# A change to a kernel

A Trainium2 kernel in raw Bass for eight cores. Each change is traced through the code before it is run; then its result is given, and at the end why.

## The inputs

From the reference program:

~~~python
D_MODEL = 1024
BATCH = 8
SEQ = 2048
DEPTH = 2
DEC_BATCH = 128
DEC_SEQ = 1
PAST_LEN = 8192
N_A_LAYERS = DEPTH // 2
N_B_LAYERS = DEPTH - N_A_LAYERS
CHUNK = 128
A_WIDTH = 2 * D_MODEL
A_GROUPS = 8
A_GROUP_DIM = A_WIDTH // A_GROUPS
HEAD_DIM = 64
N_HEADS = D_MODEL // HEAD_DIM
N_KV_HEADS = 4
GQA_GROUP = N_HEADS // N_KV_HEADS
WINDOW = 128
Q_BLOCK = 128
ROT_DIM = HEAD_DIM // 4
ROPE_THETA = 500000.0
EPS = 1e-5
BUF_LEN = min(WINDOW, PAST_LEN)
def setup_inputs(seed: int = 0) -> dict:
    key = jax.random.key(seed)
    ks = jax.random.split(key, 20)
    f32 = jnp.float32
    nrm = lambda k, shape, scale: jax.random.normal(k, shape, f32) * scale
    return {
        'x_prompt': nrm(ks[0], (BATCH, SEQ, D_MODEL), 1.0),
        'x_sample': nrm(ks[1], (DEC_BATCH, DEC_SEQ, D_MODEL), 1.0),
        'cache_k': nrm(ks[2], (DEC_BATCH, BUF_LEN, N_KV_HEADS, HEAD_DIM), 1.0),
        'cache_v': nrm(ks[3], (DEC_BATCH, BUF_LEN, N_KV_HEADS, HEAD_DIM), 1.0),
        'norm_a': 1.0 + nrm(ks[4], (N_A_LAYERS, D_MODEL), 0.1),
        'w_in_a': nrm(ks[5], (N_A_LAYERS, D_MODEL, 3 * A_WIDTH), D_MODEL ** -0.5),
        'v_norm_a': 1.0 + nrm(ks[6], (N_A_LAYERS, A_WIDTH), 0.1),
        'w_s_a': nrm(ks[7], (N_A_LAYERS, A_GROUPS, CHUNK, CHUNK), CHUNK ** -0.5),
        'b_s_a': 1.0 + nrm(ks[8], (N_A_LAYERS, A_GROUPS, CHUNK), 0.1),
        'w_out_a': nrm(ks[9], (N_A_LAYERS, A_WIDTH, D_MODEL), A_WIDTH ** -0.5),
        'kv_norm': 1.0 + nrm(ks[10], (D_MODEL,), 0.1),
        'w_kv': nrm(ks[11], (D_MODEL, 2 * N_KV_HEADS * HEAD_DIM), D_MODEL ** -0.5),
        'norm_b': 1.0 + nrm(ks[12], (N_B_LAYERS, D_MODEL), 0.1),
        'w_in_b': nrm(ks[13], (N_B_LAYERS, D_MODEL, 2 * N_HEADS * HEAD_DIM), D_MODEL ** -0.5),
        'sinks_b': nrm(ks[14], (N_B_LAYERS, N_HEADS), 1.0),
        'w_out_b': nrm(ks[15], (N_B_LAYERS, N_HEADS * HEAD_DIM, D_MODEL), (N_HEADS * HEAD_DIM) ** -0.5),
        'final_norm': 1.0 + nrm(ks[16], (D_MODEL,), 0.1),
    }
~~~

## The kernel

This version passes the check below. Parts that the changes do not touch are left out, as marked.

~~~python
import contextlib
import numpy as np
import concourse.bass as bass
import concourse.mybir as mybir
from concourse.bass_utils import run_bass_kernel_spmd
F32 = mybir.dt.float32
BF16 = mybir.dt.bfloat16
AF = mybir.ActivationFunctionType
ALU = mybir.AluOpType
AX = mybir.AxisListType
NCORES = 8
D = 1024
SEQ = 2048
NT = SEQ // 128
NS = 16
AW = 2048
EPS = 1e-5
NEG = -1.0e30
LN2 = 0.6931471805599453
class Region:
    def __init__(self, lo, hi):
        self.lo = lo
        self.hi = hi
    def take(self, n):
        at = self.lo
        self.lo += -(-n // 32) * 32
        assert self.lo <= self.hi, (self.lo, self.hi)
        return at
    def split(self, n):
        at = self.take(n)
        return Region(at, at + n)
class Count:
    def __init__(self, sem):
        self.sem = sem
        self.n = 0
    def up(self, ins):
        ins.then_inc(self.sem, 1)
        self.n += 1
        return self.n
def n_x(blk, c):
    return c + 1 if blk == 0 else 5 + (blk - 1) * 4 + c + 1
def n_v(blk, cb, c):
    return cb * 5 + c + 1 if blk == 0 else 20 + (blk - 1) * 16 + cb * 4 + c + 1
n_h = n_x
def n_cc(blk, cc):
    return blk * 16 + cc + 1
def n_z(blk, cc):
    return cc + 1 if blk == 0 else 17 + (blk - 1) * 16 + cc + 1
def n_o(blk, c, db):
    return 2 * c + db + 1 if blk == 0 else 10 + (blk - 1) * 8 + 2 * c + db + 1
def n_b(t):
    return 1 if t == 0 else 2 if t == NT else t + 2
def n_th(t, j):
    return 2 * (n_b(t) - 1) + j + 1
def y_n(t):
    return t + 1
SAMPLE_AT = {1: "tS", 2: "kS0", 3: "kS1", 4: "kS2", 5: "kS3", 6: "sS", 7: "pT", 8: "pm", 9: "oS", 10: "out0", 11: "out1"}
def build_program():
    nc = bass.Bass("TRN2", target_bir_lowering=False)
    V, S, G, P, SP = nc.vector, nc.scalar, nc.gpsimd, nc.tensor, nc.sync
    def din(name, shape):
        return nc.dram_tensor(name, list(shape), F32, kind="ExternalInput").ap()
    def dout(name, shape):
        return nc.dram_tensor(name, list(shape), F32, kind="ExternalOutput").ap()
# ... lines 65 to 95 left out
    nav = dout("nav", [NS, AW])
    h1s = nc.dram_tensor("h1s", [SEQ + 128, D], F32).ap()
    hTs = nc.dram_tensor("hTs", [NT, 128, D], BF16).ap()
    es = contextlib.ExitStack()
    with es:
        base = -(-nc.sbuf_base // 64) * 64
        top = nc.sbuf_top - 64
        es.enter_context(nc.sbuf_tensor("arena", [128, (nc.sbuf_top - base) // 128 * 32], F32))
        def sem(name):
            return es.enter_context(nc.semaphore(name))
        def sb(name, shape, dt, rg):
            n = 4 if dt == F32 else 2
            for s in shape[1:]:
                n *= s
            return nc.alloc_sbuf_tensor_at("sb_" + name, list(shape), dt, offset=rg.take(n))
        rg = Region(base, top)
        rc = rg.split(1408)
        WA = [None] * 12
# ... lines 114 to 117 left out
        bk = [es.enter_context(nc.psum_tensor(f"ps_bk{i}", [128, 512], F32)) for i in range(8)]
        bkT = [b[:].bitcast(BF16).rearrange("p (k t) -> p k t", k=8) for b in bk]
        identb = sb("identb", [128, 128], BF16, rc)
# ... lines 121 to 128 left out
        ssvs = sb("ssvs", [128, 4], F32, rc)
        sv4 = sb("sv4", [128, 4], F32, rc)
        rsv4 = sb("rsv4", [128, 4], F32, rc)
        ssv1 = sb("ssv1", [128, 1], F32, rc)
        tmv = sb("tmv", [128, 1], F32, rc)
        rsv = sb("rsv", [128, 1], F32, rc)
# ... lines 135 to 137 left out
        mhalf = sb("mhalf", [128, 4], F32, rc)
        hTsm = sb("hTsm", [128, 8, NS], BF16, rc)
        ra = Region(rg.lo, top)
        WO = [sb(f"WO{i}", [128, 16, 512], BF16, ra) for i in range(2)]
        wsTm = sb("wsTm", [128, 8, 128], BF16, ra)
        cmask = sb("cmask", [128, 128], BF16, ra)
        btile = sb("btile", [128, 8, 128], BF16, ra)
        bs0 = sb("bs0", [128, 8], F32, ra)
        w00 = sb("w00", [128, 8], F32, ra)
# ... lines 147 to 153 left out
        wsss = sb("wsss", [128, 8, NS], BF16, ra)
# ... lines 155 to 165 left out
        gvrow = wo1f[:, 0:AW]
        vf32 = wo1f[:, AW:2 * AW]
        WB = [WA[4], WA[5], WA[6], WA[7], WA[0]]
        WOB = [WA[8], WA[1]]
# ... lines 170 to 234 left out
        sSb = pD[:, 0:258].rearrange("p (a k) -> p a k", a=2)
        d_ident, d_ga, d_xss, d_gvrow, d_nav = (sem(n) for n in ("d_ident", "d_ga", "d_xss", "d_gvrow", "d_nav"))
        d_small = sem("d_small")
        d_xs = [sem(f"d_xs{i}") for i in range(2)]
        d_x0 = [sem(f"d_x0{i}") for i in range(4)]
        d_wa = [sem(f"d_wa{i}") for i in range(12)]
        d_wo = [sem(f"d_wo{i}") for i in range(2)]
        d_mix = sem("d_mix")
        d_hs = [sem(f"d_hs{i}") for i in range(2)]
        d_h1 = [sem(f"d_h1_{i}") for i in range(2)]
        d_h1s = sem("d_h1s")
        d_hTst = sem("d_hTst")
        d_hTb = [sem(f"d_hTb{i}") for i in range(3)]
# ... lines 248 to 254 left out
        pe_x, pe_v, pe_g, pe_u, pe_gs, pe_z, pe_o = (sem("pe_" + n) for n in ("x", "v", "g", "u", "gs", "z", "o"))
        act_sq, act_xn = sem("act_sq"), sem("act_xn")
        act_vsq, act_silu, act_vf = sem("act_vsq"), sem("act_silu"), sem("act_vf")
        pool_xm, pool_xr, pool_rv = sem("pool_xm"), sem("pool_xr"), sem("pool_rv")
        dve_xT, dve_v, dve_sv, dve_svm, dve_wss, dve_cm = (
            sem("dve_" + n) for n in ("xT", "v", "sv", "svm", "wss", "cm"))
        dve_y1, dve_zz, dve_h, dve_smp, dve_yTs, dve_nav = (sem("dve_" + n) for n in ("y1", "zz", "h", "smp", "yTs", "nav"))
# ... lines 262 to 276 left out
        w_in_v = w_in_a.rearrange("(k p) c -> p k c", p=128)
        w_out_v = w_out_a.rearrange("(k p) c -> p k c", p=128)
# ... lines 279 to 281 left out
        def sp_program():
            SP.dma_start(out=x0[0][:], in_=xp[0:128, :]).then_inc(d_x0[0], 16)
            SP.dma_start(out=gaT[:], in_=gaT_d[:, :]).then_inc(d_ga, 16)
            SP.dma_start(out=x0[1][:], in_=xp[128:256, :]).then_inc(d_x0[1], 16)
            SP.dma_start(out=x0[2], in_=xp[256:384, :]).then_inc(d_x0[2], 16)
            SP.dma_start(out=x0[3], in_=xp[384:512, :]).then_inc(d_x0[3], 16)
            SP.dma_start(out=hsA[0][0:NS, :], in_=xsm[:, :]).then_inc(d_xss, 16)
            SP.dma_start(out=gvrow[0:NS, :], in_=gv_row.partition_broadcast(NS)).then_inc(d_gvrow, 16)
            SP.dma_start(out=gvT[:], in_=gvT_d[:, :]).then_inc(d_small, 16)
            SP.dma_start(out=bs0[:], in_=bs0_d.partition_broadcast(128)).then_inc(d_small, 16)
            SP.dma_start(out=w00[:], in_=w00_d.partition_broadcast(128)).then_inc(d_small, 16)
            SP.dma_start(out=gkvT[:], in_=gkvT_d[:, :]).then_inc(d_small, 16)
            SP.dma_start(out=gbT[:], in_=gbT_d[:, :]).then_inc(d_small, 16)
            def store_hT(blk, c):
                SP.wait_ge(dve_hT, n_h(blk, c))
                SP.dma_start(out=hTs[blk * 4 + c], in_=wss[c][:].rearrange("p k t -> p (k t)")).then_inc(d_hTst, 16)
            for blk in range(4):
                if blk > 0:
                    store_hT(blk - 1, 2)
                    store_hT(blk - 1, 3)
                if blk == 0:
                    SP.wait_ge(dve_nav, 1)
                    SP.dma_start(out=nav[:, :], in_=vf32[0:NS, :]).then_inc(d_nav, 16)
                if blk < 3:
                    for c in range(2):
                        r0 = ((blk + 1) * 4 + c) * 128
                        SP.wait_ge(act_xn, n_x(blk, 2 + c))
                        SP.dma_start(out=xs[c][:], in_=xp[r0:r0 + 128, :]).then_inc(d_xs[c], 16)
                for c in range(2):
                    r0 = (blk * 4 + c) * 128
                    if blk == 0:
                        SP.wait_ge(pe_z, n_z(0, 16))
                        SP.wait_ge(act_xn, n_x(0, 4))
                    else:
                        SP.wait_ge(d_h1[c], nth(2 * blk))
# ... lines 317 to 339 left out
            def load_hT(t):
                if t >= 3:
                    SP.wait_ge(pe_b[4], n_b(t - 3))
                SP.dma_start(out=hTb[t % 3][:].rearrange("p k t -> p (k t)"), in_=hTs[t]).then_inc(d_hTb[t % 3], 16)
                if t >= 3:
                    SP.wait_ge(pool_rot, n_b(t - 3))
                SP.dma_start(out=rope[t % 3][:], in_=rope_d[t * 128:(t + 1) * 128, :]).then_inc(d_rope[t % 3], 16)
            def load_h1(t):
                if t >= 4:
                    SP.wait_ge(act_yn, y_n(t - 4))
                SP.dma_start(out=hsB[t % 4][:], in_=h1s[t * 128:(t + 1) * 128, :]).then_inc(d_hsB[t % 4], 16)
            def store_y(t):
                SP.wait_ge(pool_out, y_n(t))
                SP.dma_start(out=yp[t * 128:(t + 1) * 128, :], in_=yn[t % 2][:]).then_inc(d_y[t % 2], 16)
# ... lines 354 to 370 left out
            for t in range(NT + 2):
# ... lines 372 to 391 left out
                if t == 14:
                    SP.wait_ge(pool_yS, 1)
                    SP.dma_start(out=ysm[:, :], in_=hsS[0:NS, :]).then_inc(d_ys, 16)
            SP.wait_ge(d_nav, 16)
            SP.wait_ge(d_nkp, 32)
            SP.wait_ge(d_cpy, nth(2 * NS))
# ... lines 398 to 401 left out
        def pe_program():
            def x_T(blk, c):
                n = NS if c == 4 else 128
                P.wait_ge(act_xn, n_x(blk, c))
                if n_x(blk, c) == 1:
                    P.wait_ge(d_ident, 16)
                else:
                    P.wait_ge(dve_xT, n_x(blk, c) - 1)
                src = xsn[c % 2]
                for k in range(8):
                    ins = P.transpose(bkT[6][:, k, 0:n], src[0:n, k * 128:(k + 1) * 128], identb[0:n, 0:n])
                ins.then_inc(pe_x, 1)
            def v_part(blk, cb, c):
# ... lines 415 to 417 left out
                if blk == 0 and c == 0:
                    P.wait_ge(d_wa[4 + cb], 16)
                if blk > 0 and cb == 0:
                    P.wait_ge(dve_h, n_o(blk - 1, 2 + c // 2, c % 2))
                    if blk == 1 and c < 2:
                        P.wait_ge(dve_h, n_o(0, 4, c))
                if i > 4:
                    P.wait_ge(dve_v, i - 4)
                n = NS if c == 4 else 128
                pt = bk[(i - 1) % 4]
                for k in range(8):
                    lhs = xTs[:, k, :] if c == 4 else xT[:, k, c * 128:(c + 1) * 128]
                    ins = P.matmul(pt[0:n, :], lhs, WA[4 + cb][:, k, :], start=(k == 0), stop=(k == 7))
                ins.then_inc(pe_v, 1)
            def gate_up(blk, cc):
                co = (cc % 4) * 128
                wu, wg = WA[cc // 4], WA[8 + cc // 4]
                pg, pu = bk[cc % 2], bk[2 + cc % 2]
                if blk == 0 and cc % 4 == 0:
                    P.wait_ge(d_wa[8 + cc // 4], 16)
                if cc < 2:
                    P.wait_ge(dve_v, n_v(blk, 3, 4 if blk == 0 else 3))
                else:
                    P.wait_ge(act_silu, n_cc(blk, cc - 2) + (1 if blk else 0))
                for k in range(8):
                    ins = P.matmul(pg[:], wg[:, k, co:co + 128], xT[:, k, :], start=(k == 0), stop=(k == 7))
                ins.then_inc(pe_g, 1)
                if blk == 0 and cc % 4 == 0:
                    P.wait_ge(d_wa[cc // 4], 16)
                if cc >= 2:
                    P.wait_ge(dve_y1, n_cc(blk, cc - 2))
                for k in range(8):
                    ins = P.matmul(pu[:], wu[:, k, co:co + 128], xT[:, k, :], start=(k == 0), stop=(k == 7))
                ins.then_inc(pe_u, 1)
                if blk == 0:
                    for o, w in ((0, wg), (16 * NS, wu)):
# ... lines 454 to 457 left out
            def mix(blk, cc):
                pz = bk[4 + cc % 2]
                if cc == 0:
                    P.wait_ge(dve_wss, blk + 1)
                if cc >= 2:
                    P.wait_ge(dve_zz, n_cc(blk, cc - 2))
                for c in range(4):
                    ins = P.matmul(pz[:, c * 128:(c + 1) * 128], vraw[c][:, cc * 128:(cc + 1) * 128], wss[c][:, cc // 2, :],
                                   start=True, stop=True)
                ins.then_inc(pe_z, 1)
            def out_part(blk, c, db):
                i = n_o(blk, c, db)
                n = NS if c == 4 else 128
                pt = bk[(2 * c + db) % 4]
                if c < 2:
                    if 2 * c + db < 2:
                        P.wait_ge(act_silu, n_cc(blk, 15) + (1 if blk else 0))
                    else:
                        P.wait_ge(dve_y1, n_cc(blk, 15))
                else:
                    P.wait_ge(dve_h, i - 4)
                if blk == 0 and c == 0:
                    P.wait_ge(d_wo[db], 16)
                if c == 4 and db == 0:
                    P.wait_ge(dve_yTs, 1)
                for cc in range(16):
                    if c == 0 and db == 0:
                        P.wait_ge(pool_y, n_cc(blk, cc))
                    lhs = yTs[:, cc, :] if c == 4 else yT[:, cc, c * 128:(c + 1) * 128]
                    ins = P.matmul(pt[0:n, :], lhs, WO[db][:, cc, :], start=(cc == 0), stop=(cc == 15))
                ins.then_inc(pe_o, 1)
            def h_T(blk, c):
                i = n_h(blk, c)
                n = NS if c == 4 else 128
                P.wait_ge(act_hn, i)
                if i == 1:
                    P.wait_ge(act_silu, 17)
                    P.wait_ge(dve_smp, 3)
                else:
                    P.wait_ge(dve_hT, i - 1)
                for k in range(8):
                    ins = P.transpose(bkT[7][:, k, 0:n], hn[c % 2][0:n, k * 128:(k + 1) * 128], identb[0:n, 0:n])
                ins.then_inc(pe_h, 1)
            for blk in range(4):
# ... lines 502 to 521 left out
                if blk == 0:
                    P.wait_ge(dve_smp, 2)
                    P.wait_ge(dve_zz, n_cc(0, 14))
                    for cc in range(16):
                        ins = P.matmul(bk[4][:, cc * NS:(cc + 1) * NS], vraws[0:NS, cc * 128:(cc + 1) * 128],
                                       wsss[0:NS, cc // 2, :], start=True, stop=True)
                    ins.then_inc(pe_z, 1)
                for c in range(4):
                    out_part(blk, c, 0)
                    if blk < 3 and c != 1:
                        x_T(blk + 1, c)
                    out_part(blk, c, 1)
                    if blk < 3 and c == 0:
                        x_T(blk + 1, 1)
# ... lines 536 to 591 left out
            def k_T(t):
                P.wait_ge(pool_rot, n_b(t))
                P.wait_ge(act_kx, n_b(t))
                P.wait_ge(act_b2, n_b(t))
                if t == 0:
                    P.wait_ge(dve_hT, n_h(3, 3))
                for p in range(2):
                    ins = P.transpose(bkT[7][:, p, :], qk[t % 2][:, 16 + 2 * p:18 + 2 * p, :].rearrange("p h d -> p (h d)"), identb[:])
                ins.then_inc(pe_kT, 1)
            def q_T(t):
                P.wait_ge(pool_rot, n_b(t))
                P.wait_ge(act_b2, n_b(t))
                P.wait_ge(act_b1, n_b(t))
                P.wait_ge(dve_sg, n_th(NT if t == 0 else t, 0))
                for m in range(8):
                    ins = P.transpose(bkT[4][:, m, :], qk[t % 2][:, 2 * m:2 * m + 2, :].rearrange("p h d -> p (h d)"), identb[:])
                ins.then_inc(pe_qT, 1)
# ... lines 609 to 624 left out
            def p_T(s):
                P.wait_ge(act_e, s + 1)
                if s == 0:
                    P.wait_ge(dve_h, n_o(3, 3, 1))
                elif (s - 1) % 4 == 3:
                    P.wait_ge(act_PT, s // 4)
                else:
                    P.wait_ge(dve_PT, (s - 1) // 4 * 3 + (s - 1) % 4 + 1)
                for h in range(4):
                    for b in range(2):
                        ins = P.transpose(bkT[2][:, 2 * h + b, :], Pb[s % 2][:, h, b * 128:(b + 1) * 128], identb[:])
                ins.then_inc(pe_PT, 1)
# ... lines 637 to 652 left out
            def og_T(t):
                P.wait_ge(pool_og, 2 * t + 2)
                if t + 2 < NT:
                    P.wait_ge(act_b1, n_b(t + 2))
                if t > 0:
                    P.wait_ge(dve_add, 2 * (t - 1) + 1)
                for m in range(8):
                    ins = P.transpose(bkT[6][:, m, :], og[t % 2][:, m * 128:(m + 1) * 128], identb[:])
                ins.then_inc(pe_ogT, 1)
            def out(t, db):
                P.wait_ge(act_ogT, t + 1)
                if t == 0:
                    P.wait_ge(d_wa[8 if db == 0 else 1], 32)
                if db == 1:
                    if t + 2 < NT:
                        P.wait_ge(dve_qT, t + 3)
                    else:
                        P.wait_ge(dve_add, 2 * (t - 1) + 2)
                for m in range(8):
                    ins = P.matmul([pC, pA][db][:], ogT[t % 2][:, m, :], WOB[db][:, m, :], start=(m == 0), stop=(m == 7))
                ins.then_inc(pe_out, 1)
# ... lines 674 to 790 left out
            def x_norm(blk, c):
                n = NS if c == 4 else 128
                src = hsA[0] if c == 4 else x0[c] if blk == 0 else xs[c % 2]
                S.wait_ge(pool_xr, n_x(blk, c))
                S.activation(out=xsn[c % 2][0:n, :], in_=src[0:n, :], func=AF.Copy, scale=rsx[0:n, c % 2:c % 2 + 1]).then_inc(act_xn, 1)
# ... lines 796 to 811 left out
            def h_norm(blk, c):
                i = n_h(blk, c)
                n = NS if c == 4 else 128
                S.wait_ge(dve_h, n_o(blk, c, 1))
                if i > 2:
                    S.wait_ge(pe_h, i - 2)
                S.activation(out=hn[c % 2][0:n, :], in_=hsA[c % 2][0:n, :], func=AF.Square, accum_out=ssh[0:n, :]).then_inc(act_hsq, 1)
                S.wait_ge(pool_rs, i)
                S.activation(out=hn[c % 2][0:n, :], in_=hsA[c % 2][0:n, :], func=AF.Copy, scale=rsh[0:n, 0:1]).then_inc(act_hn, 1)
# ... lines 821 to 886 left out
            def tanh(t, j):
                n = NS if t == NT else 128
                S.wait_ge(pe_b[3 + j], n_b(t))
                if n_b(t) > 1:
                    S.wait_ge(dve_sg, n_th(t, j) - 2)
                S.activation(out=th[j][0:n, :], in_=pj[3 + j][0:n, :], func=AF.Tanh, scale=0.5).then_inc(act_th, 1)
            def exps(t, g):
                s = 4 * t + g
                S.wait_ge(dve_nm, s + 1)
                if s >= 2:
                    S.wait_ge(pe_PT, s - 1)
                for h in range(4):
                    ins = S.activation(out=Pb[s % 2][:, h, :], in_=Sm[s % 2][:, h, :], func=AF.Exp, scale=-1.0,
                                       bias=nm[t % 2][:, 4 * g + h:4 * g + h + 1])
                ins.then_inc(act_e, 1)
            def sink_e(t, half):
                hs = slice(8 * half, 8 * half + 8)
                S.wait_ge(pool_sm, 2 * t + half + 1)
                if t >= 2:
                    S.wait_ge(dve_den, 2 * (t - 2) + half + 1)
                S.activation(out=esk[t % 2][:, hs], in_=sm[t % 2][:, hs], func=AF.Exp).then_inc(act_es, 1)
            def y_sq(t):
                S.wait_ge(dve_add, 2 * t + 2)
                if t >= 2:
                    S.wait_ge(d_y[t % 2], nth(t // 2))
                S.activation(out=yn[t % 2][:], in_=hsB[t % 4][:], func=AF.Square, accum_out=ssy[:]).then_inc(act_ysq, 1)
            def y_norm(t):
                S.wait_ge(pool_yr, t + 1)
                S.activation(out=yn[t % 2][:], in_=hsB[t % 4][:], func=AF.Copy, scale=rsy[:, 0:1]).then_inc(act_yn, 1)
            def og_T(t):
                S.wait_ge(pe_ogT, t + 1)
                if t >= 2:
                    S.wait_ge(pe_out, 2 * (t - 2) + 2)
                S.activation(out=ogT[t % 2][:], in_=bkT[6], func=AF.Copy).then_inc(act_ogT, 1)
# ... lines 921 to 975 left out
        def dve_program():
            def x_T(blk, c):
                n = NS if c == 4 else 128
                dst = xTs[:] if c == 4 else xT[:, :, c * 128:(c + 1) * 128]
                V.wait_ge(pe_x, n_x(blk, c))
                if blk == 0 and c == 0:
                    V.wait_ge(d_ga, 16)
                V.tensor_tensor(out=dst, in0=bkT[6][:, :, 0:n], in1=gaT[:].unsqueeze(2).broadcast_to([128, 8, n]),
                                op=ALU.mult).then_inc(dve_xT, 1)
            def v_cast(blk, cb, c):
                i = n_v(blk, cb, c)
                cs = slice(cb * 512, (cb + 1) * 512)
                V.wait_ge(act_vsq, i)
                if c == 4:
                    V.tensor_copy(out=vraws[0:NS, cs], in_=bk[(i - 1) % 4][0:NS, :]).then_inc(dve_v, 1)
                else:
                    V.tensor_copy(out=vraw[c][:, cs], in_=bk[(i - 1) % 4][:]).then_inc(dve_v, 1)
            def zz(blk, cc):
                V.wait_ge(pe_z, n_z(blk, cc))
                if n_cc(blk, cc) > 2:
                    V.wait_ge(pool_y, n_cc(blk, cc) - 2)
                V.scalar_tensor_tensor(
                    out=zzb[cc % 2][:].rearrange("p (c i) -> p c i", c=4),
                    in0=bk[4 + cc % 2][:].rearrange("p (c i) -> p c i", c=4), scalar=gvT[:, cc:cc + 1],
                    in1=btile[:, cc // 2, :].unsqueeze(1).broadcast_to([128, 4, 128]),
                    op0=ALU.mult, op1=ALU.add).then_inc(dve_zz, 1)
            def h_add(blk, c, db):
                n = NS if c == 4 else 128
                hc = slice(db * 512, (db + 1) * 512)
                V.wait_ge(pe_o, n_o(blk, c, db))
                if db == 0:
                    if c == 4:
                        V.wait_ge(d_xss, 32)
                    else:
                        V.wait_ge(d_hs[c % 2], nth(2 * blk + c // 2 + 1))
                hb = hsA[0] if c == 4 else hsA[c % 2]
                V.tensor_tensor(out=hb[0:n, hc], in0=bk[(2 * c + db) % 4][0:n, :], in1=hb[0:n, hc],
                                op=ALU.add).then_inc(dve_h, 1)
            def h_T(blk, c):
                n = NS if c == 4 else 128
                V.wait_ge(pe_h, n_h(blk, c))
                dst = hTsm[:] if c == 4 else wss[c][:]
                V.tensor_copy(out=dst, in_=bkT[7][:, :, 0:n]).then_inc(dve_hT, 1)
            def fold(j):
                V.wait_ge(d_wa[(4, 5, 6, 7, 0)[j]], 32)
                if j == 0:
                    V.wait_ge(d_small, 80)
                for k in range(8):
                    gb, gk = gbT[:, k:k + 1], gkvT[:, k:k + 1]
                    w = WB[j]
                    if j == 0:
                        wq = w[:, k, 0:320].rearrange("p (x c) -> p x c", x=2)[:, :, 0:128]
                        V.tensor_scalar(out=wq, in0=wq, scalar1=gb, scalar2=None, op0=ALU.mult)
                        V.tensor_scalar(out=w[:, k, 128:160], in0=w[:, k, 128:160], scalar1=gk, scalar2=None, op0=ALU.mult)
                        ins = V.tensor_scalar(out=w[:, k, 288:512], in0=w[:, k, 288:512], scalar1=gk, scalar2=None, op0=ALU.mult)
                    elif j <= 2:
                        V.tensor_scalar(out=w[:, k, 0:384], in0=w[:, k, 0:384], scalar1=gb, scalar2=None, op0=ALU.mult)
                        ins = V.tensor_scalar(out=w[:, k, 384:512], in0=w[:, k, 384:512], scalar1=gk, scalar2=None, op0=ALU.mult)
                    else:
                        ins = V.tensor_scalar(out=w[:, k, :], in0=w[:, k, :], scalar1=gb, scalar2=None, op0=ALU.mult)
                ins.then_inc(dve_wg, 1)
            for blk in range(4):
                if blk == 0:
                    for c in range(5):
                        x_T(0, c)
                    for c in range(5):
                        v_cast(0, 0, c)
                    V.wait_ge(d_mix, 48)
                    V.tensor_tensor(out=wsTm[:], in0=wsTm[:], in1=cmask[:].unsqueeze(1).broadcast_to([128, 8, 128]),
                                    op=ALU.mult).then_inc(dve_cm, 1)
                    for cb in range(1, 4):
                        for c in range(5):
                            v_cast(0, cb, c)
                else:
                    for cb in range(4):
                        for c in range(4):
                            v_cast(blk, cb, c)
                            if cb == 0 and c == 3:
                                h_T(blk - 1, 4 if blk == 1 else 3)
                V.wait_ge(act_vsq, n_v(blk, 3, 4 if blk == 0 else 3))
                n = blk + 1 + (1 if blk else 0)
                V.reduce_sum(out=sv4[:], in_=ssv[:].rearrange("p (c b) -> p c b", c=4), axis=AX.X).then_inc(dve_sv, 1)
                V.wait_ge(dve_sv, n)
                V.tensor_scalar(out=sv4[:], in0=sv4[:], scalar1=1.0 / AW, scalar2=EPS, op0=ALU.mult,
                                op1=ALU.add).then_inc(dve_svm, 1)
                V.wait_ge(pool_rv, n)
                if blk == 0:
                    V.wait_ge(dve_cm, 1)
                if blk > 0:
                    V.wait_ge(d_hTst, nth(4 * blk))
                for c in range(4):
                    ins = V.tensor_scalar(out=wss[c][:], in0=wsTm[:], scalar1=rsv4[:, c:c + 1], scalar2=None, op0=ALU.mult)
                ins.then_inc(dve_wss, 1)
                if blk == 0:
                    V.reduce_sum(out=ssv1[0:NS, :], in_=ssvs[0:NS, :], axis=AX.X).then_inc(dve_sv, 1)
                    V.wait_ge(dve_sv, 2)
                    V.tensor_scalar(out=tmv[0:NS, :], in0=ssv1[0:NS, :], scalar1=1.0 / AW, scalar2=EPS, op0=ALU.mult,
                                    op1=ALU.add).then_inc(dve_svm, 1)
                    V.wait_ge(pool_rv, 2)
                    V.wait_ge(d_small, 80)
                    V.wait_ge(d_gvrow, 16)
                    V.tensor_tensor(out=wsss[0:NS], in0=identb[0:NS, 0:NS].unsqueeze(1).broadcast_to([NS, 8, NS]),
                                    in1=w00[0:NS].unsqueeze(2).broadcast_to([NS, 8, NS]), op=ALU.mult).then_inc(dve_smp, 1)
                    V.wait_ge(dve_smp, 1)
                    V.tensor_scalar(out=wsss[0:NS], in0=wsss[0:NS], scalar1=rsv[0:NS, 0:1], scalar2=None,
                                    op0=ALU.mult).then_inc(dve_smp, 1)
                    V.wait_ge(act_vf, 4)
                    V.scalar_tensor_tensor(out=vf32[0:NS, :], in0=vf32[0:NS, :], scalar=rsv[0:NS, 0:1], in1=gvrow[0:NS, :],
                                           op0=ALU.mult, op1=ALU.mult).then_inc(dve_nav, 1)
                for cc in range(16):
                    V.wait_ge(pe_u, n_cc(blk, cc))
                    V.wait_ge(act_silu, n_cc(blk, cc) + (1 if blk else 0))
                    V.tensor_tensor(out=yT[:, cc, :], in0=bk[2 + cc % 2][:], in1=sgb[cc % 2][:], op=ALU.mult).then_inc(dve_y1, 1)
                    if cc > 0:
                        zz(blk, cc - 1)
                    if blk == 3 and cc in (8, 12):
                        fold(cc // 4 - 2)
                zz(blk, 15)
                if blk == 0:
                    w = 16 * NS
                    v3 = lambda ap: ap.rearrange("p (c t) -> p c t", c=16)
                    V.wait_ge(act_silu, 17)
                    V.tensor_tensor(out=sgb[0][:, 0:w], in0=bk[7][:, w:2 * w], in1=sgb[0][:, 0:w], op=ALU.mult).then_inc(dve_smp, 1)
                    V.wait_ge(pe_z, n_z(0, 16))
                    V.wait_ge(pool_y, 15)
                    V.tensor_tensor(out=v3(zzb[0][:, 0:w]), in0=v3(bk[4][:, 0:w]),
                                    in1=gvT[:].unsqueeze(2).broadcast_to([128, 16, NS]), op=ALU.mult).then_inc(dve_smp, 1)
                    V.wait_ge(dve_smp, 4)
                    V.tensor_tensor(out=zzb[0][:, 0:w].rearrange("p (g r) -> p g r", g=8),
                                    in0=zzb[0][:, 0:w].rearrange("p (g r) -> p g r", g=8),
                                    in1=bs0[:].unsqueeze(2).broadcast_to([128, 8, 2 * NS]), op=ALU.add).then_inc(dve_smp, 1)
                    V.wait_ge(dve_smp, 5)
                    V.tensor_tensor(out=yTs[:].rearrange("p c t -> p (c t)"), in0=zzb[0][:, 0:w], in1=sgb[0][:, 0:w],
                                    op=ALU.mult).then_inc(dve_yTs, 1)
                for c in range(4):
                    h_add(blk, c, 0)
                    if blk < 3 and c != 1:
                        x_T(blk + 1, c)
                    h_add(blk, c, 1)
                    if blk < 3 and c == 0:
                        x_T(blk + 1, 1)
# ... lines 1117 to 1124 left out
            def gate(t, j):
                n = NS if t == NT else 128
                dst = sgS if t == NT else sg[t % 2]
                cs = slice(512 * j, 512 * j + 512)
                V.wait_ge(act_th, n_th(t, j))
                if 2 <= t < NT:
                    V.wait_ge(pool_sgr, 2 * (t - 2) + j + 1)
                V.scalar_tensor_tensor(out=dst[0:n, cs], in0=th[j][0:n, :], scalar=1.0, in1=pj[3 + j][0:n, :], op0=ALU.add,
                                       op1=ALU.mult).then_inc(dve_sg, 1)
            def k_T(t):
                V.wait_ge(pe_kT, t + 1)
                if t == 0:
                    V.wait_ge(pool_set, 1)
                if t >= 2:
                    V.wait_ge(pe_S, 4 * (t - 2) + 4)
                V.tensor_copy(out=kTr[:, :, t % 3, :], in_=bkT[7][:, 0:2, :]).then_inc(dve_kT, 1)
            def q_T(t):
                V.wait_ge(pe_qT, t + 1)
                if t >= 2:
                    V.wait_ge(pe_S, 4 * (t - 2) + 4)
                V.tensor_copy(out=qT[t % 2][:], in_=bkT[4]).then_inc(dve_qT, 1)
# ... lines 1146 to 1158 left out
            def p_T(s):
                V.wait_ge(pe_PT, s + 1)
                if s >= 2:
                    V.wait_ge(pe_PV, s - 1)
                V.tensor_copy(out=PTb[s % 2][:], in_=bkT[2]).then_inc(dve_PT, 1)
# ... lines 1164 to 1178 left out
            def add(t, db):
                hc = slice(db * 512, (db + 1) * 512)
                V.wait_ge(pe_out, 2 * t + db + 1)
                if db == 0:
                    V.wait_ge(d_hsB[t % 4], nth(t // 4 + 1))
                V.tensor_tensor(out=hsB[t % 4][:, hc], in0=[pC, pA][db][:], in1=hsB[t % 4][:, hc], op=ALU.add).then_inc(dve_add, 1)
# ... lines 1185 to 1246 left out
            V.tensor_scalar(out=sinkl[:], in0=sink[:], scalar1=LN2, scalar2=None, op0=ALU.add)
            V.tensor_scalar(out=sinkcn[:], in0=sinkc[:], scalar1=-1.0, scalar2=None, op0=ALU.mult).then_inc(dve_set, 1)
            for t in (0, NT):
                gate(t, 0)
# ... lines 1251 to 1279 left out
        def pool_program():
            def load_wa(i):
                G.dma_start(out=WA[i][:], in_=w_in_v[:, :, i * 512:(i + 1) * 512]).then_inc(d_wa[i], 16)
            def x_rs(blk, c):
                i = n_x(blk, c)
                n = NS if c == 4 else 128
                G.wait_ge(act_sq, i)
                col = slice(c % 2, c % 2 + 1)
                G.tensor_scalar(out=tmx[0:n, col], in0=ssx[0:n, col], scalar1=1.0 / D, scalar2=EPS, op0=ALU.mult,
                                op1=ALU.add).then_inc(pool_xm, 1)
                G.wait_ge(pool_xm, i)
                G.tensor_tensor(out=rsx[0:n, col], in0=tmx[0:n, col], in1=mhalf[0:n, 0:1], op=ALU.pow).then_inc(pool_xr, 1)
            def v_rs(blk):
                G.wait_ge(dve_svm, blk + 1 + (1 if blk else 0))
                G.tensor_tensor(out=rsv4[:], in0=sv4[:], in1=mhalf[:], op=ALU.pow).then_inc(pool_rv, 1)
            G.memset(mhalf[:], -0.5).then_inc(pool_c, 1)
            G.dma_start(out=identb[:], in_=ident_d[:, :]).then_inc(d_ident, 16)
            load_wa(4)
            load_wa(5)
            G.wait_ge(pool_c, 1)
            x_rs(0, 0)
            load_wa(6)
            x_rs(0, 1)
            load_wa(7)
            x_rs(0, 2)
            G.dma_start(out=cmask[:], in_=cmask_d[:, :]).then_inc(d_mix, 16)
            G.dma_start(out=wsTm[:].rearrange("p g i -> p (g i)"), in_=wsT_d[:, :]).then_inc(d_mix, 16)
            x_rs(0, 3)
            G.dma_start(out=btile[:].rearrange("p g i -> p (g i)"), in_=bs_d.partition_broadcast(128)).then_inc(d_mix, 16)
            load_wa(0)
            x_rs(0, 4)
            for i in (8, 1, 9, 2, 10, 3, 11):
                load_wa(i)
            G.dma_start(out=WO[0][:], in_=w_out_v[:, :, 0:512]).then_inc(d_wo[0], 16)
            v_rs(0)
            G.wait_ge(dve_svm, 2)
            G.tensor_tensor(out=rsv[0:NS, :], in0=tmv[0:NS, :], in1=mhalf[0:NS, 0:1], op=ALU.pow).then_inc(pool_rv, 1)
            G.wait_ge(d_nav, 16)
            G.dma_start(out=WO[1][:], in_=w_out_v[:, :, 512:1024]).then_inc(d_wo[1], 16)
            def h_rs(blk, c):
                i = n_h(blk, c)
                n = NS if c == 4 else 128
                G.wait_ge(act_hsq, i)
                G.tensor_scalar(out=msh[0:n, :], in0=ssh[0:n, :], scalar1=1.0 / D, scalar2=EPS, op0=ALU.mult,
                                op1=ALU.add).then_inc(pool_ms, 1)
                G.wait_ge(pool_ms, i)
                G.tensor_tensor(out=rsh[0:n, :], in0=msh[0:n, :], in1=mhalf[0:n, 0:1], op=ALU.pow).then_inc(pool_rs, 1)
            def mul_y(blk, cc):
                G.wait_ge(dve_zz, n_cc(blk, cc))
                G.tensor_tensor(out=yT[:, cc, :], in0=zzb[cc % 2][:], in1=yT[:, cc, :], op=ALU.mult).then_inc(pool_y, 1)
            for blk in range(4):
                if blk > 0:
                    v_rs(blk)
                if blk == 3:
                    G.wait_ge(pe_v, n_v(3, 3, 3))
                    for j in range(4):
                        G.dma_start(out=WB[j][:], in_=w_b_v[:, :, j * 512:(j + 1) * 512]).then_inc(d_wa[4 + j], 16)
                for cc in range(16):
                    if cc > 0:
                        mul_y(blk, cc - 1)
                    if blk < 3 and cc in (5, 9):
                        x_rs(blk + 1, cc // 4 - 1)
                    if blk == 3 and cc == 4:
                        G.wait_ge(pe_u, n_cc(3, 3))
                        G.dma_start(out=WB[4][:], in_=w_b_v[:, :, 2048:2560]).then_inc(d_wa[0], 16)
                        G.wait_ge(pe_g, n_cc(3, 3))
                        G.dma_start(out=WOB[0][:], in_=w_outb_v[:, :, 0:512]).then_inc(d_wa[8], 16)
                    if blk == 3 and cc == 8:
                        G.wait_ge(pe_u, n_cc(3, 7))
                        G.dma_start(out=WOB[1][:], in_=w_outb_v[:, :, 512:1024]).then_inc(d_wa[1], 16)
                mul_y(blk, 15)
                for c in range(4):
                    t = blk * 4 + c
                    if blk < 3 and c < 2:
                        x_rs(blk + 1, c + 2)
                    G.wait_ge(dve_h, n_o(blk, c, 1))
                    G.dma_start(out=h1s[t * 128:(t + 1) * 128, :], in_=hsA[c % 2][:]).then_inc(d_h1[c % 2], 16)
                    h_rs(blk, c)
                if blk == 0:
                    G.wait_ge(dve_h, n_o(0, 4, 1))
                    G.dma_start(out=h1s[SEQ:SEQ + NS, :], in_=hsA[0][0:NS, :]).then_inc(d_h1s, 16)
                    h_rs(0, 4)
            G.wait_ge(pe_o, n_o(3, 3, 1))
            G.memset(kTr[:, :, 2, :], 0.0)
            G.memset(va[2][:, :, 0:64], 0.0)
# ... lines 1365 to 1367 left out
            def rotary(t):
# ... lines 1369 to 1379 left out
                G.tensor_tensor(out=rA[0:n].rearrange("p x h d -> p (x h) d"), in0=x[0:n].rearrange("p (h d) -> p h d", d=8),
                                in1=rp[0:n, 0:8].unsqueeze(1).broadcast_to([n, 40, 8]), op=ALU.mult).then_inc(pool_ra, 1)
                for w in range(2):
                    G.tensor_tensor(out=rB[0:n, w], in0=x[0:n, 160 * w:160 * w + 160].rearrange("p (h d) -> p h d", d=8),
# ... lines 1384 to 1392 left out
            def sink_m(t, half):
                hs = slice(8 * half, 8 * half + 8)
                G.wait_ge(dve_nm, 4 * t + 2 * half + 2)
                if t >= 2:
                    G.wait_ge(act_es, 2 * (t - 2) + half + 1)
                G.tensor_tensor(out=sm[t % 2][:, hs], in0=nm[t % 2][:, hs], in1=sinkl[:, hs], op=ALU.add).then_inc(pool_sm, 1)
# ... lines 1399 to 1416 left out
            def y_rs(t):
                G.wait_ge(act_ysq, t + 1)
                G.tensor_scalar(out=msy[:], in0=ssy[:], scalar1=1.0 / D, scalar2=EPS, op0=ALU.mult, op1=ALU.add).then_inc(pool_ym, 1)
                G.wait_ge(pool_ym, t + 1)
                G.tensor_tensor(out=rsy[:], in0=msy[:], in1=mhalf[:, 0:1], op=ALU.pow).then_inc(pool_yr, 1)
            def y_out(t):
                G.wait_ge(act_yn, t + 1)
                if t == 0:
                    G.wait_ge(d_gf, 16)
                G.tensor_tensor(out=yn[t % 2][:], in0=yn[t % 2][:], in1=gfrow[:], op=ALU.mult).then_inc(pool_out, 1)
# ... lines 1427 to 1481 left out
    cmask = (j <= i).astype(np.float32)
# ... lines 1483 to 1489 left out
def _head_order():
    return np.array([4 * (2 * (c // 4) + half) + c % 4 for c in range(8) for half in range(2)])
_NC_CACHE = {}
def kernel(x_prompt, x_sample, cache_k, cache_v, norm_a, w_in_a, v_norm_a, w_s_a, b_s_a, w_out_a,
# ... lines 1494 to 1505 left out
    shared = dict(
# ... lines 1507 to 1511 left out
        w00=f(np.asarray(w_s_a)[0, :, 0, 0]), bs=f(np.asarray(b_s_a)[0].reshape(-1)),
        bs0=f(np.asarray(b_s_a)[0, :, 0]), sinks=f(np.asarray(sinks_b).reshape(-1)[ho]),
        sinkc=f(np.tile(np.asarray(sinks_b).reshape(-1)[ho].reshape(2, 8).T, (NS, 1))),
# ... lines 1515 to 1531 left out
    R = res.results
# ... lines 1533 to 1538 left out
    nav = np.concatenate([R[c]["nav"] for c in range(NCORES)]).reshape(1, 128, 1, AW).astype(np.float32)
    return (y_prompt, y_sample, nk_p, nv_p, nk_s, nv_s, nav)
~~~

## The check

Each version is built for the chip and then run in the instruction-level simulator with its race detector on. The run must end, and the outputs must be finite and agree with the reference within bounds. A version can fail by a data race, a semaphore race, a deadlock, NaN or inf, wrong values, a read of memory that it has not written, or a refusal by the build. The simulator fills memory that was never written with NaN and refuses most reads of bytes that still belong to an earlier tile.

## Change 1, to the kernel above

~~~diff
--- before.py
+++ after.py
@@ -47,6 +47,8 @@
 def n_z(blk, cc):
     return cc + 1 if blk == 0 else 17 + (blk - 1) * 16 + cc + 1
 def n_o(blk, c, db):
+    if blk == 0 and c < 2:
+        return 2 * db + c + 1
     return 2 * c + db + 1 if blk == 0 else 10 + (blk - 1) * 8 + 2 * c + db + 1
 def n_b(t):
     return 1 if t == 0 else 2 if t == NT else t + 2
@@ -238,6 +240,7 @@
         d_xs = [sem(f"d_xs{i}") for i in range(2)]
         d_x0 = [sem(f"d_x0{i}") for i in range(4)]
         d_wa = [sem(f"d_wa{i}") for i in range(12)]
+        d_wa8b, d_wa0b = sem("d_wa8b"), sem("d_wa0b")
         d_wo = [sem(f"d_wo{i}") for i in range(2)]
         d_mix = sem("d_mix")
         d_hs = [sem(f"d_hs{i}") for i in range(2)]
@@ -286,6 +289,7 @@
             SP.dma_start(out=x0[2], in_=xp[256:384, :]).then_inc(d_x0[2], 16)
             SP.dma_start(out=x0[3], in_=xp[384:512, :]).then_inc(d_x0[3], 16)
             SP.dma_start(out=hsA[0][0:NS, :], in_=xsm[:, :]).then_inc(d_xss, 16)
+            SP.wait_ge(d_wa[4], 16)
             SP.dma_start(out=gvrow[0:NS, :], in_=gv_row.partition_broadcast(NS)).then_inc(d_gvrow, 16)
             SP.dma_start(out=gvT[:], in_=gvT_d[:, :]).then_inc(d_small, 16)
             SP.dma_start(out=bs0[:], in_=bs0_d.partition_broadcast(128)).then_inc(d_small, 16)
@@ -300,13 +304,15 @@
                     store_hT(blk - 1, 2)
                     store_hT(blk - 1, 3)
                 if blk == 0:
-                    SP.wait_ge(dve_nav, 1)
-                    SP.dma_start(out=nav[:, :], in_=vf32[0:NS, :]).then_inc(d_nav, 16)
+                    SP.wait_ge(pe_v, n_v(0, 3, 4))
                 if blk < 3:
                     for c in range(2):
                         r0 = ((blk + 1) * 4 + c) * 128
                         SP.wait_ge(act_xn, n_x(blk, 2 + c))
                         SP.dma_start(out=xs[c][:], in_=xp[r0:r0 + 128, :]).then_inc(d_xs[c], 16)
+                if blk == 0:
+                    SP.wait_ge(dve_nav, 1)
+                    SP.dma_start(out=nav[:, :], in_=vf32[0:NS, :]).then_inc(d_nav, 16)
                 for c in range(2):
                     r0 = (blk * 4 + c) * 128
                     if blk == 0:
@@ -435,6 +441,8 @@
                 pg, pu = bk[cc % 2], bk[2 + cc % 2]
                 if blk == 0 and cc % 4 == 0:
                     P.wait_ge(d_wa[8 + cc // 4], 16)
+                if blk == 0 and cc == 2:
+                    P.wait_ge(d_wa8b, 16)
                 if cc < 2:
                     P.wait_ge(dve_v, n_v(blk, 3, 4 if blk == 0 else 3))
                 else:
@@ -444,6 +452,8 @@
                 ins.then_inc(pe_g, 1)
                 if blk == 0 and cc % 4 == 0:
                     P.wait_ge(d_wa[cc // 4], 16)
+                if blk == 0 and cc == 2:
+                    P.wait_ge(d_wa0b, 16)
                 if cc >= 2:
                     P.wait_ge(dve_y1, n_cc(blk, cc - 2))
                 for k in range(8):
@@ -466,7 +476,6 @@
                                    start=True, stop=True)
                 ins.then_inc(pe_z, 1)
             def out_part(blk, c, db):
-                i = n_o(blk, c, db)
                 n = NS if c == 4 else 128
                 pt = bk[(2 * c + db) % 4]
                 if c < 2:
@@ -475,7 +484,7 @@
                     else:
                         P.wait_ge(dve_y1, n_cc(blk, 15))
                 else:
-                    P.wait_ge(dve_h, i - 4)
+                    P.wait_ge(dve_h, n_o(blk, c - 2, db))
                 if blk == 0 and c == 0:
                     P.wait_ge(d_wo[db], 16)
                 if c == 4 and db == 0:
@@ -526,7 +535,15 @@
                         ins = P.matmul(bk[4][:, cc * NS:(cc + 1) * NS], vraws[0:NS, cc * 128:(cc + 1) * 128],
                                        wsss[0:NS, cc // 2, :], start=True, stop=True)
                     ins.then_inc(pe_z, 1)
-                for c in range(4):
+                if blk == 0:
+                    out_part(0, 0, 0)
+                    x_T(1, 0)
+                    out_part(0, 1, 0)
+                    out_part(0, 0, 1)
+                    x_T(1, 1)
+                    out_part(0, 1, 1)
+                    h_T(0, 0)
+                for c in range(2 if blk == 0 else 0, 4):
                     out_part(blk, c, 0)
                     if blk < 3 and c != 1:
                         x_T(blk + 1, c)
@@ -1034,15 +1051,28 @@
                     else:
                         ins = V.tensor_scalar(out=w[:, k, :], in0=w[:, k, :], scalar1=gb, scalar2=None, op0=ALU.mult)
                 ins.then_inc(dve_wg, 1)
+            def sample_v():
+                V.reduce_sum(out=ssv1[0:NS, :], in_=ssvs[0:NS, :], axis=AX.X).then_inc(dve_sv, 1)
+                V.wait_ge(dve_sv, 2)
+                V.tensor_scalar(out=tmv[0:NS, :], in0=ssv1[0:NS, :], scalar1=1.0 / AW, scalar2=EPS, op0=ALU.mult,
+                                op1=ALU.add).then_inc(dve_svm, 1)
+                V.wait_ge(pool_rv, 2)
+                V.wait_ge(d_small, 80)
+                V.wait_ge(d_gvrow, 16)
+                V.tensor_tensor(out=wsss[0:NS], in0=identb[0:NS, 0:NS].unsqueeze(1).broadcast_to([NS, 8, NS]),
+                                in1=w00[0:NS].unsqueeze(2).broadcast_to([NS, 8, NS]), op=ALU.mult).then_inc(dve_smp, 1)
+                V.wait_ge(dve_smp, 1)
+                V.tensor_scalar(out=wsss[0:NS], in0=wsss[0:NS], scalar1=rsv[0:NS, 0:1], scalar2=None,
+                                op0=ALU.mult).then_inc(dve_smp, 1)
+                V.wait_ge(act_vf, 4)
+                V.scalar_tensor_tensor(out=vf32[0:NS, :], in0=vf32[0:NS, :], scalar=rsv[0:NS, 0:1], in1=gvrow[0:NS, :],
+                                       op0=ALU.mult, op1=ALU.mult).then_inc(dve_nav, 1)
             for blk in range(4):
                 if blk == 0:
                     for c in range(5):
                         x_T(0, c)
                     for c in range(5):
                         v_cast(0, 0, c)
-                    V.wait_ge(d_mix, 48)
-                    V.tensor_tensor(out=wsTm[:], in0=wsTm[:], in1=cmask[:].unsqueeze(1).broadcast_to([128, 8, 128]),
-                                    op=ALU.mult).then_inc(dve_cm, 1)
                     for cb in range(1, 4):
                         for c in range(5):
                             v_cast(0, cb, c)
@@ -1058,36 +1088,26 @@
                 V.wait_ge(dve_sv, n)
                 V.tensor_scalar(out=sv4[:], in0=sv4[:], scalar1=1.0 / AW, scalar2=EPS, op0=ALU.mult,
                                 op1=ALU.add).then_inc(dve_svm, 1)
+                if blk == 0:
+                    V.wait_ge(d_small, 80)
+                    V.wait_ge(d_mix, 48)
+                    V.tensor_tensor(out=wsTm[:], in0=wsTm[:], in1=cmask[:].unsqueeze(1).broadcast_to([128, 8, 128]),
+                                    op=ALU.mult).then_inc(dve_cm, 1)
+                    V.wait_ge(dve_cm, 1)
                 V.wait_ge(pool_rv, n)
-                if blk == 0:
-                    V.wait_ge(dve_cm, 1)
                 if blk > 0:
                     V.wait_ge(d_hTst, nth(4 * blk))
                 for c in range(4):
                     ins = V.tensor_scalar(out=wss[c][:], in0=wsTm[:], scalar1=rsv4[:, c:c + 1], scalar2=None, op0=ALU.mult)
                 ins.then_inc(dve_wss, 1)
-                if blk == 0:
-                    V.reduce_sum(out=ssv1[0:NS, :], in_=ssvs[0:NS, :], axis=AX.X).then_inc(dve_sv, 1)
-                    V.wait_ge(dve_sv, 2)
-                    V.tensor_scalar(out=tmv[0:NS, :], in0=ssv1[0:NS, :], scalar1=1.0 / AW, scalar2=EPS, op0=ALU.mult,
-                                    op1=ALU.add).then_inc(dve_svm, 1)
-                    V.wait_ge(pool_rv, 2)
-                    V.wait_ge(d_small, 80)
-                    V.wait_ge(d_gvrow, 16)
-                    V.tensor_tensor(out=wsss[0:NS], in0=identb[0:NS, 0:NS].unsqueeze(1).broadcast_to([NS, 8, NS]),
-                                    in1=w00[0:NS].unsqueeze(2).broadcast_to([NS, 8, NS]), op=ALU.mult).then_inc(dve_smp, 1)
-                    V.wait_ge(dve_smp, 1)
-                    V.tensor_scalar(out=wsss[0:NS], in0=wsss[0:NS], scalar1=rsv[0:NS, 0:1], scalar2=None,
-                                    op0=ALU.mult).then_inc(dve_smp, 1)
-                    V.wait_ge(act_vf, 4)
-                    V.scalar_tensor_tensor(out=vf32[0:NS, :], in0=vf32[0:NS, :], scalar=rsv[0:NS, 0:1], in1=gvrow[0:NS, :],
-                                           op0=ALU.mult, op1=ALU.mult).then_inc(dve_nav, 1)
                 for cc in range(16):
                     V.wait_ge(pe_u, n_cc(blk, cc))
                     V.wait_ge(act_silu, n_cc(blk, cc) + (1 if blk else 0))
                     V.tensor_tensor(out=yT[:, cc, :], in0=bk[2 + cc % 2][:], in1=sgb[cc % 2][:], op=ALU.mult).then_inc(dve_y1, 1)
                     if cc > 0:
                         zz(blk, cc - 1)
+                    if blk == 0 and cc == 1:
+                        sample_v()
                     if blk == 3 and cc in (8, 12):
                         fold(cc // 4 - 2)
                 zz(blk, 15)
@@ -1107,7 +1127,15 @@
                     V.wait_ge(dve_smp, 5)
                     V.tensor_tensor(out=yTs[:].rearrange("p c t -> p (c t)"), in0=zzb[0][:, 0:w], in1=sgb[0][:, 0:w],
                                     op=ALU.mult).then_inc(dve_yTs, 1)
-                for c in range(4):
+                if blk == 0:
+                    h_add(0, 0, 0)
+                    x_T(1, 0)
+                    h_add(0, 1, 0)
+                    h_add(0, 0, 1)
+                    x_T(1, 1)
+                    h_add(0, 1, 1)
+                    h_T(0, 0)
+                for c in range(2 if blk == 0 else 0, 4):
                     h_add(blk, c, 0)
                     if blk < 3 and c != 1:
                         x_T(blk + 1, c)
@@ -1302,20 +1330,18 @@
             x_rs(0, 1)
             load_wa(7)
             x_rs(0, 2)
+            G.dma_start(out=WA[8][:, :, 0:256], in_=w_in_v[:, :, 4096:4352]).then_inc(d_wa[8], 16)
+            G.dma_start(out=WA[0][:, :, 0:256], in_=w_in_v[:, :, 0:256]).then_inc(d_wa[0], 16)
+            x_rs(0, 3)
             G.dma_start(out=cmask[:], in_=cmask_d[:, :]).then_inc(d_mix, 16)
             G.dma_start(out=wsTm[:].rearrange("p g i -> p (g i)"), in_=wsT_d[:, :]).then_inc(d_mix, 16)
-            x_rs(0, 3)
             G.dma_start(out=btile[:].rearrange("p g i -> p (g i)"), in_=bs_d.partition_broadcast(128)).then_inc(d_mix, 16)
-            load_wa(0)
             x_rs(0, 4)
-            for i in (8, 1, 9, 2, 10, 3, 11):
+            G.dma_start(out=WA[8][:, :, 256:512], in_=w_in_v[:, :, 4352:4608]).then_inc(d_wa8b, 16)
+            G.dma_start(out=WA[0][:, :, 256:512], in_=w_in_v[:, :, 256:512]).then_inc(d_wa0b, 16)
+            for i in (9, 1, 10, 2, 11, 3):
                 load_wa(i)
             G.dma_start(out=WO[0][:], in_=w_out_v[:, :, 0:512]).then_inc(d_wo[0], 16)
-            v_rs(0)
-            G.wait_ge(dve_svm, 2)
-            G.tensor_tensor(out=rsv[0:NS, :], in0=tmv[0:NS, :], in1=mhalf[0:NS, 0:1], op=ALU.pow).then_inc(pool_rv, 1)
-            G.wait_ge(d_nav, 16)
-            G.dma_start(out=WO[1][:], in_=w_out_v[:, :, 512:1024]).then_inc(d_wo[1], 16)
             def h_rs(blk, c):
                 i = n_h(blk, c)
                 n = NS if c == 4 else 128
@@ -1328,15 +1354,20 @@
                 G.wait_ge(dve_zz, n_cc(blk, cc))
                 G.tensor_tensor(out=yT[:, cc, :], in0=zzb[cc % 2][:], in1=yT[:, cc, :], op=ALU.mult).then_inc(pool_y, 1)
             for blk in range(4):
-                if blk > 0:
-                    v_rs(blk)
+                v_rs(blk)
                 if blk == 3:
                     G.wait_ge(pe_v, n_v(3, 3, 3))
                     for j in range(4):
                         G.dma_start(out=WB[j][:], in_=w_b_v[:, :, j * 512:(j + 1) * 512]).then_inc(d_wa[4 + j], 16)
                 for cc in range(16):
+                    if blk == 0 and cc == 2:
+                        G.wait_ge(dve_svm, 2)
+                        G.tensor_tensor(out=rsv[0:NS, :], in0=tmv[0:NS, :], in1=mhalf[0:NS, 0:1], op=ALU.pow).then_inc(pool_rv, 1)
                     if cc > 0:
                         mul_y(blk, cc - 1)
+                    if blk == 0 and cc == 4:
+                        G.wait_ge(d_nav, 16)
+                        G.dma_start(out=WO[1][:], in_=w_out_v[:, :, 512:1024]).then_inc(d_wo[1], 16)
                     if blk < 3 and cc in (5, 9):
                         x_rs(blk + 1, cc // 4 - 1)
                     if blk == 3 and cc == 4:
~~~

### Trace

1. Hunks in order.
- `n_o`: for blk 0 and c < 2 it returns `2 * db + c + 1`.
- Semaphores `d_wa8b` and `d_wa0b` are new.
- SP: `d_wa[4]` is waited for before `gvrow`. The nav store moves after the block 1 `xs` loads, and `pe_v` >= 20 stands in its old place.
- `gate_up`: two waits are added at cc 2.
- `out_part`: the bank wait becomes `n_o(blk, c - 2, db)`.
- PE and DVE: block 0's first two token tiles run in the order (0,0),(1,0),(0,1),(1,1), with `x_T(1, 0)`, `x_T(1, 1)` and `h_T(0, 0)` placed among them.
- DVE: the sample chain becomes `sample_v()` at cc 1, and the mask multiply moves after `dve_svm`.
- Pool: WA[8] and WA[0] load in halves and earlier, `x_rs(0, 3)` moves ahead of the mask loads, `v_rs(0)` joins the loop, `rsv` is computed at cc 2 and WO[1] loads at cc 4.

2. The numbering. Block 0 gives (0,0)=1, (1,0)=2, (0,1)=3, (1,1)=4, then (2,0)=5 up to (4,1)=10. PE issues `out_part` in that order, and DVE issues `h_add` in that order. Does some waiter still assume the old numbers? `h_norm(0, 0)` and Pool's h1s store wait for `n_o(0,0,1)` = 3, and both halves of `hsA[0]` (counts 1 and 3) are then written. For c = 1 the number is 4, with halves 2 and 4. `v_part` uses only c >= 2. Block 1 starts at 11. The counts agree.

3. Banks of `out_part`. Tile (2,0) uses bank 0 and waits for 1, the reader of (0,0). Tile (2,1) uses bank 1 and waits for 3, the reader of (0,1). Tile (3,0) uses bank 2 and waits for 2; (3,1) uses bank 3 and waits for 4. Tile (4,0) uses bank 0 and waits for 5; (4,1) uses bank 1 and waits for 6. With the old `i - 4`, (2,1) would have waited for 2, which is now another bank's reader; the replacement matches. For blk > 0, `n_o(blk, c - 2, db)` equals i - 4.

4. First use of those banks. (0,0) waits for `act_silu` 16 and for `pool_y` 1 to 16. (1,0) goes to bank 2 and waits for `dve_y1` 16. (0,1) goes to bank 1 after `act_silu` 16. (1,1) goes to bank 3 after `dve_y1` 16. Does (1,0) read WO[0] unwaited? (0,0) waited for `d_wo[0]` earlier on the same in-order queue, and (0,1) waits for `d_wo[1]` before (1,1). This closes.

5. Can the new interleaving deadlock? PE runs out(0,0), x_T(1,0), out(1,0), out(0,1), x_T(1,1), out(1,1), h_T(0,0). DVE runs h_add and x_T in the same sequence. `x_T(1, 1)` needs `act_xn` 7; Pool issues `x_rs(1, 0)` and `x_rs(1, 1)` at cc 5 and cc 9, before any of this. `h_add(0, 1, 0)` needs `d_hs[1]`. The printed waits of SP's c loop for blk 0 are `pe_z` 17 and `act_xn` 5, neither of which depends on an `h_add`; the load itself is left out. `h_T(0, 0)` needs `act_hn` 1, hence `dve_h` 3 and Pool's `h_rs(0, 0)`, which follows `x_rs(1, 2)`. That needs tile (1,2) squared, and x_T(1,0) is already issued. No cycle shows in the printed lines. The tail of the c loop is left out; an `h_T(0, 0)` after c = 1 fits `n_h` and the later deferred `h_T(0, 4)`.

6. Bank 7 for `h_T(0, 0)`: PE waits for `act_silu` 17 and `dve_smp` 3. DVE's third `dve_smp` reads `bk[7]` and precedes the h_adds. `x_T` stays on bank 6 with the `dve_xT` chain 6, 7 intact, and the xT columns it overwrites were read by gates earlier on PE, ahead of the `pe_x` that DVE waits for.

7. `sample_v` at cc 1. Does Pool reach `rsv` without waiting on something behind it? DVE runs y1(0), y1(1), zz(0), then the reduce (`dve_sv` 2) and `dve_svm` 2, then waits for `pool_rv` 2. Pool runs `v_rs(0)` (`pool_rv` 1), cc 1 `mul_y(0)` on `dve_zz` 1, and cc 2 the `dve_svm` 2 wait, then `rsv` (`pool_rv` 2), before `mul_y(1)`. zz(0) precedes `sample_v`, so DVE proceeds. Had `rsv` stood after `mul_y(1)`, it would have waited for zz(1), behind `sample_v`; it stands before. Block 1 expects n = 3, and 1, 2, 3 come in Pool order.

8. Same-engine dependencies inside `sample_v`. `ssv1` is followed by a wait for `dve_sv` 2, and `wsss` by a wait for `dve_smp` 1. The Trainium skill's Vector engine page says the DRAIN after every DVE op does not make a same-engine read after write safe, so these waits matter; they moved along. `ssvs` is covered by `act_vsq` 20, waited for before the cc loop. PE's sample matmuls still wait for `dve_smp` 2.

9. The mask multiply. `wsTm` is waited for by `d_mix` 48, multiplied, then `dve_cm` 1 is waited for before `wss`. zz reads `gvT`, whose `d_small` wait used to stand before the cc loop and would now come too late for zz(0) inside `sample_v`. The added `V.wait_ge(d_small, 80)` before the mask closes this. `btile` is covered by `d_mix` 48. PE's mix(0) needs `dve_wss` 1 only, so nothing circular arises.

10. WO[1] against `gvrow` and `vf32`, which overlay it. Pool at cc 4 waits for `d_nav` 16, then loads. The store follows `dve_nav` 1, the last reader of `gvrow`, and its completion ends the read of `vf32`. SP reaches the store after `pe_v` 20 and `act_xn` 3 and 4, all early. DVE passes `sample_v` with Pool only at cc 2, so Pool's wait at cc 4 ends.

11. Split weights. gate_up cc 0 and cc 1 use columns 0:256, covered by `d_wa[8]` and `d_wa[0]` at 16. cc 2 uses 256:384 and waits for `d_wa8b` before the gate and `d_wa0b` before the up matmuls; cc 3 follows. 4096 is 8 × 512, so the DRAM columns are right. The later reloads bring `d_wa[0]` and `d_wa[8]` to 32, as `fold` and `out` expect, because the second halves count elsewhere. The casting loads stay on the Pool queue, as the skill's DMA page requires.

12. Earlier writes. Could WA[8] or WA[0], now loaded after `x_rs(0, 2)`, or `xs`, no longer behind `dve_nav`, overlay something live? The definitions of `x0` and `xs` are left out. `xs[c]` keeps `act_xn` 3 and 4, and `pe_v` 20 is added. No printed line shows an overlay of WA[8] or WA[0] by block 0 inputs, though this cannot be fully closed.

13. SP's wait for `d_wa[4]`: Pool issues that load before any wait on SP's later small loads, so no cycle arises. Every `d_small` reader waits for 80.

14. Weighing. The reordered numbering, banks, sample chain and split loads each have a matching wait. The riskiest new access is the later WO[1] load over `vf32`, closed by `G.wait_ge(d_nav, 16)`; next is `gvT` in zz(0), closed by the added `d_small` wait. What remains is an unseen overlay at the earlier weight loads. The forecast is a pass.

Verdict before the run: it passes the check (chance of passing: 80 in 100).

### Result

The version passed the check.

## Why change 1 passed

A near version failed with a data race:

~~~text
RaceCondition: Single-core race (core 0)
READ(sb_gvT_57) without proper synchronization with prior op WRITE(sb_gvT_57) that updates d_small to 16, but this READ only waited on d_small >= 0. The prior op is SDMA packets on HWDGE queue of SP (qSPDynamicHW) engines 0,1,2,3,4,5,6,7,8,9,10,11,12,13,14,15 (#7 on engine 0).
Prior Instruction I-208 :  SP DMACopy out=[dt.float32@sb_gvT_57_set:[[16, 128], [1, 16]]] in=[dt.float32@gvT_set:[[16, 128], [1, 16]]] queue=qSPDynamicHW mode=Copy oob_is_err=True cce_op=AluOpType.bypass single_packet=False ant_dge_precooked=True  update:S[d_small]+=16
[cut]
~~~

From that version to this one:

~~~diff
--- before.py
+++ after.py
@@ -1090,4 +1090,5 @@
                                 op1=ALU.add).then_inc(dve_svm, 1)
                 if blk == 0:
+                    V.wait_ge(d_small, 80)
                     V.wait_ge(d_mix, 48)
                     V.tensor_tensor(out=wsTm[:], in0=wsTm[:], in1=cmask[:].unsqueeze(1).broadcast_to([128, 8, 128]),
~~~

The sharpest risk is `gvT` in `zz(0, 0)`. SP loads it with one of five DMAs on `d_small`, each adding 16, and DVE reads it as `scalar=gvT[:, cc:cc + 1]`. In the kernel before the change, DVE's `V.wait_ge(d_small, 80)` stood in the block 0 code ahead of the `cc` loop. That wait now sits in `sample_v()`, which runs at `cc == 1` after `zz(blk, cc - 1)` has already issued `zz(0, 0)`. The added `V.wait_ge(d_small, 80)` before the mask multiply restores the order on DVE's queue.

The near version differs by that line alone. Its message names the write to `sb_gvT_57` by I-208, which takes `d_small` to 16, and a read that "only waited on d_small >= 0". The cut message does not name the reader; in the printed lines only `zz(0, 0)` reads `gvT` on DVE with no `d_small` wait ahead of it.

The deciding rule comes from the message and the Trainium skill's DMA page: only the full count shows that the data has landed, and a reader must be ordered after that. As five DMAs share the semaphore, 80 is the value that shows all have landed, whereas 16 could be filled by increments of several. The removed wait on a chip was not run.

The trace in hindsight. The forecast was right. No step that the verdict rests on is false; step 1's "in halves and earlier" holds only for the first halves, since the second half of WA[0] now follows `x_rs(0, 4)`, which the whole load used to precede. Step 9 decided it: it saw that the old `d_small` wait "would now come too late for zz(0)" and named the added line, which the near version's race confirms. Step 14 ranked that second, behind the WO[1] load, whose `d_nav` wait also holds. Steps 5, 12 and 14 rested partly on left-out lines: the `hsA` loads, the tail of the token loops, and where `x0` and `xs` lie. The pass settles those doubts for the simulator; it shows nothing about a chip.

To carry over. When a block containing a semaphore wait moves later on an engine's queue, list every later reader on that engine that relied on it, and check that each still follows a wait for the full count, which is that of all DMAs sharing that semaphore where they are in flight together.
